# A change to a kernel

A Trainium2 kernel in Tile for eight cores. Each change is traced through the code before it is run; then its result is given, and at the end why.

## The inputs

From the reference program:

~~~python
D_MODEL = 1024
BATCH = 1
SEQ = 512
DEPTH = 2
GRID_W = 64
CTX_LEN = 256
N_MIXERS = 2
N_A = (DEPTH + 1) // 2
N_B = DEPTH // 2
MLA_HEADS = 8
QK_NOPE = 128
QK_ROPE = 64
V_DIM = 128
QK_DIM = QK_NOPE + QK_ROPE
Q_LORA = 384
KV_LORA = 256
ROPE_THETA = 10000.0
Q_BLOCK = 128
GM_CHUNK = 128
GM_GROUPS = 8
GM_HALF = 2 * D_MODEL
GM_GROUP_DIM = GM_HALF // GM_GROUPS
FFN_HIDDEN = 4 * D_MODEL
N_MOD = 6
EPS = 1e-6
kernel_name = "hybrid_mla_gmlp_prefix_dit"
_drawn_inputs = setup_float32
def setup_float32(seed: int = 0) -> dict:
    key = jax.random.key(0)
    ks = jax.random.split(key, 32)
    D = D_MODEL
    def nrm(k, shape, scale):
        return jax.random.normal(k, shape, jnp.float32) * scale
    def gain(k, shape):
        return 1.0 + 0.05 * jax.random.normal(k, shape, jnp.float32)
    return {
        "x": nrm(ks[0], (BATCH, SEQ, D), 1.0),
        "c": nrm(ks[1], (BATCH, D), 1.0),
        "ctx": nrm(ks[2], (BATCH, CTX_LEN, D), 1.0),
        "c_ctx": nrm(ks[3], (D,), 1.0),
        "ada_w": nrm(ks[4], (DEPTH, D, N_MOD * D), 0.5 * D ** -0.5),
        "ada_b": nrm(ks[5], (DEPTH, N_MOD * D), 0.01),
        "norm_mix_g": gain(ks[6], (DEPTH, D)),
        "norm_ffn_g": gain(ks[7], (DEPTH, D)),
        "mla_wq_a": nrm(ks[8], (N_A, D, Q_LORA), D ** -0.5),
        "mla_q_a_norm": gain(ks[9], (N_A, Q_LORA)),
        "mla_wq_b": nrm(ks[10], (N_A, Q_LORA, MLA_HEADS * QK_DIM), Q_LORA ** -0.5),
        "mla_wkv_a": nrm(ks[11], (N_A, D, KV_LORA + QK_ROPE), D ** -0.5),
        "mla_kv_a_norm": gain(ks[12], (N_A, KV_LORA)),
        "mla_wkv_b": nrm(ks[13], (N_A, KV_LORA, MLA_HEADS * (QK_NOPE + V_DIM)), KV_LORA ** -0.5),
        "mla_q_norm": gain(ks[14], (N_A, QK_DIM)),
        "mla_k_norm": gain(ks[15], (N_A, QK_DIM)),
        "mla_wo": nrm(ks[16], (N_A, MLA_HEADS * V_DIM, D), (MLA_HEADS * V_DIM) ** -0.5),
        "gm_w_in": nrm(ks[17], (N_B, D, 2 * GM_HALF), D ** -0.5),
        "gm_ln_g": gain(ks[18], (N_B, GM_HALF)),
        "gm_ln_b": nrm(ks[19], (N_B, GM_HALF), 0.02),
        "gm_ws": nrm(ks[20], (N_B, GM_GROUPS, GM_CHUNK, GM_CHUNK), GM_CHUNK ** -0.5),
        "gm_bs": gain(ks[21], (N_B, GM_GROUPS, GM_CHUNK)),
        "gm_w_out": nrm(ks[22], (N_B, GM_HALF, D), GM_HALF ** -0.5),
        "ffn_w1": nrm(ks[23], (DEPTH, D, FFN_HIDDEN), D ** -0.5),
        "ffn_w2": nrm(ks[24], (DEPTH, FFN_HIDDEN, D), FFN_HIDDEN ** -0.5),
    }
def setup_float32(seed=0):
    import zlib
    import numpy as np
    out = dict(_drawn_inputs(seed))
    spreads = {}
    factors = {'ctx': 5.172,
     'norm_mix_g': 3.273,
     'mla_q_a_norm': 8.0,
     'mla_kv_a_norm': 8.0,
     'mla_q_norm': 8.0,
     'mla_k_norm': 8.0,
     'gm_ln_g': 5.787,
     'gm_ln_b': 25.782,
     'gm_bs': 5.685,
     'norm_ffn_g': 4.388}
    for name, (base, spread) in spreads.items():
        noise = np.random.default_rng([zlib.crc32(name.encode()), seed]).standard_normal(out[name].shape)
        drawn = base * np.exp(spread * noise) if base else spread * noise
        out[name] = __import__('jax').numpy.asarray(drawn.astype(out[name].dtype))
    for name, factor in factors.items():
        out[name] = (out[name] * factor).astype(out[name].dtype)
    return out
def setup_inputs():
    return {k: jnp.asarray(v).astype(jnp.bfloat16) for k, v in setup_float32(0).items()}
~~~

## The kernel

This version passes the check below. Parts that the changes do not touch are left out, as marked.

~~~python
from contextlib import ExitStack
import numpy as np
import concourse.bass as bass
from concourse import mybir
BF = mybir.dt.bfloat16
F16 = mybir.dt.float16
F32 = mybir.dt.float32
I32 = mybir.dt.int32
AF = mybir.ActivationFunctionType
OP = mybir.AluOpType
AX = mybir.AxisListType
EPS = 1e-6
QSC = 1.0 / 16.0
def input_shard_spec():
    a = ("core_a", "core_b", "hbm")
    return {
        "ctx": (None, a, None),
        "c": (None, a),
        "c_ctx": (a,),
        "ada_w": (None, a, None),
        "ffn_w1": (None, None, a),
        "ffn_w2": (None, a, None),
# ... lines 23 to 30 left out
def _rope_table():
    tok = np.arange(512)
    row, col = (tok // 64).astype(np.float32), (tok % 64).astype(np.float32)
    inv = (np.float32(10000.0) ** (-np.arange(0, 32, 2, dtype=np.float32) / 32)).astype(np.float32)
    ar, ac = row[:, None] * inv[None], col[:, None] * inv[None]
    ang = np.concatenate([ar, ar, ac, ac], axis=-1)
    return np.concatenate([np.cos(ang).T, np.sin(ang).T], axis=0).astype(np.float32)
def _const_table():
    import ml_dtypes
    out = np.zeros((128, 384), np.float32)
    out[:, 0:128] = np.eye(128)
    e = np.eye(64)
    out[:, 128:256] = np.block([[e, e], [e, e]])
    p = np.zeros((64, 64))
    for j in range(64):
        p[j ^ 16, j] = 1
    out[0:64, 256:384] = np.concatenate([e, p], axis=1)
    return out.astype(ml_dtypes.bfloat16)
def kernel(tc, ins, outs):
    nc = tc.nc
    V, A, G, PE, SY = nc.vector, nc.scalar, nc.gpsimd, nc.tensor, nc.sync
    rope_d = nc.inline_tensor(_rope_table(), name="rope_tab")
    const_d = nc.inline_tensor(_const_table(), name="const_tab")
    ET = mybir.EngineType
    def dep(inst, on, why):
        tc.add_manual_dep(inst.ins, on.ins.name,
                          mybir.DependencyInfo(mybir.DependencyClass.Sync, mybir.DependencyReason.DATA), reason=why)
    with tc.sbuf_pool(name="wts", bufs=1) as wp, tc.sbuf_pool(name="work", bufs=2) as wk, \
# ... lines 59 to 61 left out
        def T(shape, dt, name):
            return wp.tile(shape, dt, name=name)
        def M(shape, dt, name, bufs=1):
            return mp.tile(shape, dt, name=name, bufs=bufs)
        def W(shape, dt, name):
            return wk.tile(shape, dt, name=name)
        def bank(name="bk"):
            return ps.tile([128, 512], F32, name=name, tag="bank", bufs=4)
        def dbank(name="db"):
            return ps.tile([128, 1024], F32, name=name, tag="dbank", bufs=2)
# ... lines 72 to 80 left out
        hr = [[[T([128, 8, 32, 4], F16, f"hr{i}{s}{h}") for h in range(2)] for s in range(2)] for i in range(2)]
        pr = [[[T([128, 8, 4, 32], BF, f"pr{i}{s}{h}") for h in range(2)] for s in range(2)] for i in range(2)]
        pieces = ((0, 2), (2, 2), (4, 2), (6, 1), (7, 1))
        prq = [T([128, 2, 128 * n], BF, f"prq{q}") for q, (_, n) in enumerate(pieces)]
# ... lines 85 to 88 left out
        shared = [m1r, m2r, m3r, m4r, kvr, kpr, pesr, qr, *orr, wo, f0, *lnr, *prq]
        for grp in (hr, pr):
            for i in range(2):
                for s in range(2):
# ... lines 93 to 106 left out
        def kp(ap):
            return ap.rearrange("(k p) f -> p k f", p=128)
        def col(ap):
            return ap.rearrange("(p o) -> p o", o=1)
        V.memset(pesr[:], 0.0)
        with tc.collective(replica_groups=[list(range(8))], shared_outs=[t[:] for t in shared], sems=46) as cc, \
                tc.manual_schedule(engines={ET.PE, ET.Pool, ET.DVE, ET.Activation, ET.SP}):
            sem_i = [0]
            def bcast(out, in_, repeat=None, rearrange=None, before=None, wait=True):
                if before is None:
                    s, n, outs_ = cc.sems[sem_i[0]], 0, []
                    sem_i[0] += 1
                else:
                    s, n, outs_ = before
                kw = dict(repeat=repeat) if repeat else dict(rearrange=rearrange)
                inc = cc.remote_dma_broadcast_einops(out, in_, remote_sem=s, **kw)
                if not wait:
                    return s, n + inc, outs_ + [out]
                cc.wait_inc(s, n + inc, acquire=outs_ + [out])
            def load(out, in_, gate=None):
                i = SY.dma_start(out=out, in_=in_)
                if gate is not None:
                    dep(i, gate, "load gate")
                return i
# ... lines 131 to 172 left out
            def rstd_act(out, ms, scale):
                A.activation(out, ms, AF.Ln, bias=epsc[:], scale=scale)
                A.activation(out, out, AF.Exp, scale=-0.5)
            def warm(pool, n, w=512):
                p = pool()
                for _ in range(n):
                    PE.matmul(p[:, 0:w], lhsT=onb[:], rhs=one5[:, 0:w], start=True, stop=True)
# ... lines 180 to 193 left out
            pv = ps.tile([128, 1024], BF, name="pv", tag="bank", bufs=4)
# ... lines 195 to 204 left out
            A.activation(f0[0:96, 0, :], xs[:], AF.Square, accum_out=xrs[:])
            A.activation(xrs[:], xrs[:], AF.Ln, bias=epsc[0:96, :], scale=1.0 / 1024)
            A.activation(xrs[:], xrs[:], AF.Exp, scale=-0.5)
            px = ps.tile([128, 8, 96], BF, name="px", tag="bank", bufs=4)
# ... lines 209 to 222 left out
            pv = ps.tile([128, 1024], BF, name="pv", tag="bank", bufs=4)
            warm(bank, 3, 256)
            PE.transpose(pv[:, 0:37], rows[:], idb[0:37, 0:37])
            pv2 = ps.tile([128, 1024], BF, name="pv2", tag="bank", bufs=4)
# ... lines 227 to 236 left out
            def rot_cols(eng, t, base, lo, hi):
                src = t[:, lo:hi, base:base + 64].rearrange("p k (g h i) -> p k g h i", g=2, h=2)
                dst = t[:, lo:hi, base + 64:base + 128].rearrange("p k (g h i) -> p k g h i", g=2, h=2)
                eng.tensor_scalar(dst[:, :, :, 0, :], src[:, :, :, 1, :], -1.0, None, OP.mult)
                eng.tensor_copy(dst[:, :, :, 1, :], src[:, :, :, 0, :])
# ... lines 242 to 251 left out
            for k in range(5, 8):
                A.activation(hT[:, k, 0:64], xr[:, k, 0:64], AF.Identity, bias=m1f[:, k, 0:1], scale=g1f[:, k, 0:1])
                if k == 5:
                    A.activation(hT[:, k, 64:96], xr[:, k, 64:96], AF.Identity, bias=m1f[:, k, 1:2], scale=g1f[:, k, 1:2])
                else:
                    G.tensor_scalar(hT[:, k, 64:96], xr[:, k, 64:96], g1f[:, k, 1:2], m1f[:, k, 1:2], OP.mult, OP.add)
# ... lines 258 to 273 left out
            for k in ko:
                if k == 4:
                    PE.matmul(pg[:, 0:2], lhsT=perm, rhs=gcol[:], start=True, stop=True)
                for t in range(3):
                    PE.matmul(pkv[:, 96 * t:96 * t + 96], lhsT=wa[:, k, 384 + 128 * t:512 + 128 * t],
                              rhs=hT[:, k, :], start=(k == 0 and t == 0), stop=(k == 4 and t == 2))
            gpe = T([128, 2], F32, "gpe")
            V.tensor_copy(gpe[:], pg[:, 0:2])
# ... lines 282 to 291 left out
            def qproj(t):
                for k in range(8):
                    PE.matmul(pq[:, 64 * t:64 * t + 64], lhsT=wa[:, k, 128 * t:128 * t + 128],
                              rhs=hT[:, k, 0:64], start=(k == 0), stop=(k == 7))
# ... lines 296 to 335 left out
                def __init__(self, w, nb, recv, lo, name, alloc):
                    self.w, self.nb, self.recv, self.lo, self.name = w, nb, recv, lo, name
                    self.p = alloc()
                def mms(self, lo, hi):
                    for j in range(lo, hi):
                        PE.matmul(self.p[:, j:j + 1], lhsT=self.w[:, 128 * j:128 * j + 128], rhs=cT[:, 0:1],
                                  start=True, stop=True)
                def send(self):
                    nb, lo = self.nb, self.lo
                    sm = T([128, nb], F32, self.name + "s")
                    V.scalar_tensor_tensor(sm[:], bcol[:, lo:lo + nb], 0.125, self.p[:, 0:nb], OP.mult, OP.add)
                    bcast(self.recv[:], sm[:], repeat="R p f -> S p R f")
            def modsum(nb, recv, name):
                m = T([128, nb], F32, name)
                V.tensor_reduce(out=m[:], in_=recv[:].rearrange("p r f -> p f r"), axis=AX.X, op=OP.add)
                return m
# ... lines 352 to 354 left out
            def ffn_views(t, l):
                w1, w2 = kp(ins["ffn_w1"][l]), kp(ins["ffn_w2"][l])
                tv = t[:, 0:4, :].rearrange("p a b -> p (a b)").rearrange("p (k f) -> p k f", k=8)
                return tv, t[:, 4:8, :], w1, w2
            w10, w20, w1d, w2d = ffn_views(f0, 0)
            def load_w10(j, gate=None):
                load(w10[:, 2 * j:2 * j + 2, :], w1d[:, 2 * j:2 * j + 2, :], gate)
# ... lines 362 to 370 left out
            def load_ada3(j, gate=None):
                load(ada3[:, 1024 * j:1024 * j + 1024], ins["ada_w"][1, :, 1024 * j:1024 * j + 1024], gate)
            def ktok(b, g):
                return kpr[:, :, 32 * g:32 * g + 32] if b == 2 else kvr[:, :, b, 32 * g:32 * g + 32]
# ... lines 375 to 394 left out
            def qmm(s, h):
                for b in range(3):
                    PE.matmul(pq_[s][:, 256 * h:256 * h + 256], lhsT=wqb[:, b, 128 * h:128 * h + 128],
                              rhs=qr[:, :, b, 32 * s:32 * s + 32], start=(b == 0), stop=(b == 2))
# ... lines 399 to 401 left out
            def kstat(g):
                o = slice(256 * g, 256 * g + 256)
                p = pks[:, o] if g < 2 else pk2[:, 0:256]
                PE.matmul(p, lhsT=onb[:], rhs=sqk[:, o], start=True, stop=False)
                PE.matmul(p, lhsT=e0[:], rhs=pesr[:, :, 32 * g:32 * g + 32], start=False, stop=True)
            qmm(0, 0)
            kstat(0)
            kstat(1)
            A.activation(rk[:, kcols[0]], pks[:, kcols[0]], AF.Ln, bias=epsc[:], scale=1.0 / 192)
            qmm(0, 1)
            kstat(2)
            A.activation(rk[:, kcols[1]], pk2[:, 0:256], AF.Ln, bias=epsc[:], scale=1.0 / 192)
            qmm(1, 0)
            qmm(1, 1)
# ... lines 416 to 419 left out
            def qnope(s):
                o = slice(256 * s, 256 * s + 256)
                V.tensor_copy(qn[:, o], pq_[s][:, 0:256])
                G.tensor_tensor(sqn[:, o], qn[:, o], qn[:, o], OP.mult)
            def qrope(s):
                o = slice(256 * s, 256 * s + 256)
                V.tensor_tensor(qp[:, o], pq_[s][:, 256:512], tabq[:, o], OP.mult)
                A.activation(sqp[:, o], pq_[s][0:64, 256:512], AF.Square)
# ... lines 428 to 435 left out
            def scores(t):
                S = dbank()
                for g in range(3):
                    PE.matmul(S[:, 256 * g:256 * g + 256], lhsT=qn[:, 128 * t:128 * t + 128],
                              rhs=kn[:, 256 * g:256 * g + 256], start=True, stop=False)
                    PE.matmul(S[:, 256 * g:256 * g + 256], lhsT=qp[:, 128 * t:128 * t + 128], rhs=ktok(2, g),
                              start=False, stop=True)
                Ss[t] = S
            def top(t):
                Sp = mp.tile([128, 768], F32, name="Sp", bufs=2)
                mx = wk.tile([128, 1], F32, name="mx")
                V.tensor_tensor_reduce(out=Sp[:], in0=Ss[t][:, 0:768], in1=rk[:], scale=1.0, scalar=-3.0e38,
                                       op0=OP.mult, op1=OP.max, accum_out=mx[:])
                nmx = wk.tile([128, 1], F32, name="nmx")
                V.tensor_scalar(nmx[:], mx[:], srq[t // 2][:, t % 2:t % 2 + 1], -1.0, OP.mult, OP.mult)
                Sps[t], nms[t] = Sp, nmx
            def expo(t):
                P = mp.tile([128, 768], F16, name="P", bufs=3)
                sm = M([128, 1], F32, f"sm{t}")
                A.activation(P[:], Sps[t][:], AF.Exp, bias=nms[t][:], scale=srq[t // 2][:, t % 2:t % 2 + 1], accum_out=sm[:])
                Ps[t] = (P, sm)
            def normp(t):
                sm = Ps[t][1]
                V.reciprocal(sm[:], sm[:])
                dgs[t] = M([128, 128], F16, f"dgs{t}")
                if t == 3:
                    A.activation(dgs[t][:], idf[:], AF.Copy, scale=sm[:])
                else:
                    G.tensor_scalar(dgs[t][:], idf[:], sm[:], None, OP.mult)
            def flip(t, pp):
                s, u = divmod(t, 2)
                if u == 0:
                    PTs[s] = mp.tile([128, 6, 256], F16, name="PT", bufs=2)
                for b in range(6):
                    PE.transpose(pp[:, b, :], Ps[t][0][:, 128 * b:128 * b + 128], idf[:])
                return pp
            def values(s):
                po = bank()
                for b in (4, 5, 0, 1, 2, 3):
                    PE.matmul(po[:, 0:256], lhsT=vv[:, b, :], rhs=PTs[s][:, b, :], start=(b == 4), stop=(b == 3))
                return po
            rss = {}
            def scaled(s):
                pb = bank()
                for u in range(2):
                    PE.matmul(pb[:, 128 * u:128 * u + 128], lhsT=onh1[:], rhs=dgs[2 * s + u][:], start=True, stop=True)
                rs = W([128, 256], F32, "rs")
                A.copy(rs[:], pb[:, 0:256])
                rss[s] = rs
            def normed(s, po):
                i = V.tensor_tensor(osb[:, 256 * s:256 * s + 256], po[:, 0:256], rss[s][:], OP.mult)
                bcast(orr[s][:], osb[:, 256 * s:256 * s + 256].rearrange("p (r t) -> p r t", r=8),
                      rearrange="R p S f -> S p R f")
                return i
            pqs = [bank(), bank()]
            srq = [M([128, 2], F32, f"srq{s}") for s in range(2)]
            def qstat(s):
                for t in range(2):
                    o = slice(256 * s + 128 * t, 256 * s + 128 * t + 128)
                    PE.matmul(pqs[s][:, t:t + 1], lhsT=sqn[:, o], rhs=onb[:, 0:1], start=True, stop=False)
                    PE.matmul(pqs[s][:, t:t + 1], lhsT=sqp[:, o], rhs=onb[0:64, 0:1], start=False, stop=True)
                A.activation(srq[s][:], pqs[s][:, 0:2], AF.Ln, bias=epsc[:], scale=1.0 / 192)
                A.activation(srq[s][:], srq[s][:], AF.Exp, bias=lnqs[:], scale=-0.5)
            scores(0)
            qstat(0)
# ... lines 501 to 510 left out
            def vmm(js):
                for j in js:
                    g, h = divmod(j, 2)
                    for b in range(2):
                        PE.matmul(pvs[j // 4][:, 128 * (j % 4):128 * (j % 4) + 128],
                                  lhsT=ckc[:, b, g, 128 * h:128 * h + 128],
                                  rhs=wkvb[:, b, 128:256], start=(b == 0), stop=(b == 1))
# ... lines 518 to 522 left out
            def pbank():
                return ps.tile([128, 6, 128], F16, name="pp", tag="bank", bufs=4)[:]
# ... lines 525 to 538 left out
            pt = ps.tile([128, 2048], F16, name="db", tag="dbank", bufs=2)
# ... lines 540 to 558 left out
            def project1(u, pw, bs):
                for b in bs:
                    for h in range(8):
                        PE.matmul(pw[:, 32 * b:32 * b + 32], lhsT=wo[:, h, 512 * u + 128 * b:512 * u + 128 * b + 128],
                                  rhs=orr[1][:, h, :], start=(h == 0), stop=(h == 7))
            def gated1(u, pw):
                o = slice(4 * u, 4 * u + 4)
                x1t = W([128, 128], F32, "red")[:].rearrange("p (a b) -> p a b", a=4)
                V.tensor_tensor(x1t, pw[:, 0:128].rearrange("p (a b) -> p a b", a=4),
                                m2[:, o].unsqueeze(2).broadcast_to([128, 4, 32]), OP.mult)
                V.tensor_tensor(x1[1][:, o, :], x1t, xT[:, o, 32:64], OP.add)
            def project(s):
                for b in range(8):
                    pw = bank()
                    for h in range(8):
                        PE.matmul(pw[:, 0:32], lhsT=wo[:, h, 128 * b:128 * b + 128], rhs=orr[s][:, h, :],
                                  start=(h == 0), stop=(h == 7))
                    V.scalar_tensor_tensor(x1[s][:, b, :], pw[:, 0:32], m2[:, b:b + 1],
                                           xT[:, b, 32 * s:32 * s + 32], OP.mult, OP.add)
            project(0)
            class Norm:
                def __init__(self, s, x, gain, shift, dst, *pb):
                    self.pb = pb
                    self.s, self.x, self.gain, self.shift, self.dst = s, x, gain, shift, dst
                    self.sq = W([128, 8, 32], BF, "sq")
                def square(self, h):
                    A.activation(self.sq[:, 4 * h:4 * h + 4, :], self.x[:, 4 * h:4 * h + 4, :], AF.Square)
                def xgain(self):
                    self.xg = W([128, 8, 32], F32, "xg")
                    G.tensor_tensor(self.xg[:], self.x[:], self.gain.unsqueeze(2).broadcast_to([128, 8, 32]), OP.mult)
                def rstd_a(self):
                    pn = bk[0](*self.pb)
                    for k in range(8):
                        PE.matmul(pn[:, 0:32], lhsT=onb[:], rhs=self.sq[:, k, :], start=(k == 0), stop=(k == 7))
                    r = W([128, 32], F32, "nr")
                    rstd_act(r[:], pn[:, 0:32], 1.0 / 1024)
                    self.r = r[:]
                def rstd_p1(self):
                    self.pn = pn = bk[0](*self.pb)
                    for k in range(8):
                        PE.matmul(pn[0:32, 0:1], lhsT=self.sq[:, k, :], rhs=onb[:, 0:1], start=(k == 0), stop=(k == 7))
                def rstd_p1b(self):
                    ms = W([32, 1], F32, "ms")
                    V.tensor_scalar(ms[:], self.pn[0:32, 0:1], 1.0 / 1024, EPS, OP.mult, OP.add)
                    rt = W([32, 1], F32, "rt")
                    G.tensor_tensor(rt[:], ms[:], half[0:32, 0:1], OP.pow)
                    self.rt = rt
                def diag(self):
                    self.dg = W([32, 32], F16, "dg")
                    V.tensor_scalar(self.dg[:], idf[0:32, 0:32], self.rt[:], None, OP.mult)
                def rstd_p2(self):
                    PE.matmul(self.pn[:, 64:96], lhsT=onh, rhs=self.dg[:], start=True, stop=True)
                    self.r = self.pn[:, 64:96]
                def send(self, h):
                    lo, n = [(0, 4), (4, 4)][h] if len(self.dst) == 2 else [(0, 2), (2, 2), (4, 4)][h]
                    o = slice(lo, lo + n)
                    xn = W([128, 4, 32], F32, "xn")[:, 0:n, :]
                    V.tensor_tensor(xn, self.xg[:, o, :], self.r.unsqueeze(1).broadcast_to([128, n, 32]), OP.mult)
                    hs = W([128, 32, n], F16, f"hs{lo}{n}")
                    i = V.tensor_tensor(hs[:].rearrange("p t k -> p k t"), xn,
                                        self.shift[:, o].unsqueeze(2).broadcast_to([128, n, 32]), OP.add)
                    bcast(self.dst[h][:].rearrange("p r t k -> p r (t k)"), hs[:].rearrange("p t k -> p (t k)"),
                          repeat="R p f -> S p R f")
                    return i
            def start_norm(n):
                n.square(0)
                n.square(1)
                n.xgain()
            def reduce_v(dst, x, recv, h):
                t = W([128, 128], F32, "red")
                V.tensor_reduce(out=t[:], in_=recv[h][:].rearrange("p r a b -> p (a b) r"), axis=AX.X, op=OP.add)
                V.tensor_tensor(dst[:, 4 * h:4 * h + 4, :].rearrange("p a b -> p (a b)"), t[:],
                                x[:, 4 * h:4 * h + 4, :].rearrange("p a b -> p (a b)"), OP.add)
            def mids(n, x, recv):
                def first():
                    reduce_v(n.x, x, recv, 0)
                    n.square(0)
                def second():
                    reduce_v(n.x, x, recv, 1)
                def third():
                    n.square(1)
                    n.xgain()
                return first, second, third
            shf0, gff0 = m2[:, 8:16], m2[:, 24:32]
            hflat = hr[0][0][0][:].rearrange("p r t k -> p (r t k)")
            hA0 = [hflat[:, 512 * q:512 * q + 512].rearrange("p (r t k) -> p r t k", r=8, t=32) for q in range(2)] + [hr[0][0][1]]
            nA = Norm(0, x1[0], gf[0][:], shf0, hA0)
            start_norm(nA)
            pw0 = bank()
            project1(0, pw0, range(3))
            nA.rstd_a()
            pw1 = bank()
            project1(0, pw0, range(3, 4))
            project1(1, pw1, range(4))
            nA.send(0)
            nA.send(1)
            g = nA.send(2)
            for j in range(1, 4):
                load(w20[:, j:j + 1, :], w2d[:, j:j + 1, :], gate=g if j == 1 else None)
# ... lines 658 to 667 left out
            def bank2(i):
                return pp2.tile([128, 512], F32, name=f"k{i}", tag=f"k{i}", bufs=1)
# ... lines 670 to 673 left out
            def L(shape, dt, name, bufs=1):
                return lp.tile(shape, dt, name=name, bufs=bufs)
# ... lines 676 to 680 left out
            def hview(h, k):
                t, j = (h[k // 4], k % 4) if len(h) == 2 else (h[min(k // 2, 2)], k % 4 if k > 3 else k % 2)
                return t[:, :, :, j].rearrange("p r t -> p (r t)")
            class Out:
                def __init__(self, w, src, nk, gate, dst):
                    self.w, self.src, self.nk, self.gate, self.dst = w, src, nk, gate, dst
                def piece(self, q, banks):
                    b0, nb = pieces[q]
                    n = 128 * nb
                    part = W([128, 2, n], BF, f"pq{q}")
                    ps_ = [bank2(i) for i in banks]
                    two = len(ps_) > 1
                    outs_ = [ps_[a][:, 0:n] if two else ps_[0][:, n * a:n * a + n] for a in range(2)]
                    wq = self.w[:, :, 128 * b0:128 * b0 + n] if b0 < 4 else w2g[:, :, 128 * (b0 - 4):128 * (b0 - 4) + n]
                    kss = [range(0, 2), range(2, 4)] if two else [range(4)]
                    for ks in kss:
                        for a in range(2):
                            for k in ks:
                                PE.matmul(outs_[a], lhsT=self.src[:, k, 128 * a:128 * a + 128], rhs=wq[:, k, :],
                                          start=(k == 0), stop=(k == 3))
                    if b0 < 4:
                        for a in range(2):
                            i = V.tensor_tensor(part[:, a, :], outs_[a], grow[:, 128 * b0:128 * b0 + n], OP.mult)
                    elif two:
                        i = A.copy(part[:, 0, :], outs_[0])
                        V.tensor_copy(part[:, 1, :], outs_[1])
                    else:
                        i = A.copy(part[:].rearrange("p a f -> p (a f)"), ps_[0][:, 0:2 * n])
                    bcast(self.dst[q][:], part[:], rearrange="R (S t) a f -> S (R t) a f")
                    return i
                def mms(self, ps_, h, bbs, ks):
                    for k in ks:
                        for bb in bbs:
                            b = 4 * h + bb
                            PE.matmul(ps_[bb][:, 0:256], lhsT=self.w[:, k, 128 * b:128 * b + 128],
                                      rhs=self.src[:, k, :], start=(k == 0), stop=(k == self.nk - 1))
                def evac(self, ps_, h):
                    part = W([128, 8, 4, 32], BF, f"part{h}")
                    for bb in range(4):
                        b = 4 * h + bb
                        o = part[:, :, bb, :]
                        i = ps_[bb][:, 0:256].rearrange("p (r t) -> p r t", r=8)
                        if bb % 2 == 0:
                            A.activation(o, i, AF.Copy, scale=self.gate[:, b:b + 1])
                        else:
                            last = V.tensor_scalar(o, i, self.gate[:, b:b + 1], None, OP.mult)
                    bcast(self.dst[h][:].rearrange("p r a b -> p r (a b)"), part[:].rearrange("p r a b -> p r (a b)"),
                          rearrange="R p S f -> S p R f")
                    return last
                def half(self, h, banks, hook=None):
                    ps_ = [bank2(i) for i in banks]
                    self.mms(ps_, h, range(4), [0, 1])
                    if self.nk == 4:
                        if hook is not None:
                            hook()
                        for bb in range(4):
                            self.mms(ps_, h, [bb], [2, 3])
                    return self.evac(ps_, h)
                def half_by_tokens(self, h, banks):
                    part = by_tokens(W([128, 8, 4, 32], BF, f"part{h}"))
                    ps_ = [bank2(i) for i in banks]
                    for k in range(self.nk):
                        for a in range(2):
                            PE.matmul(ps_[a][:], lhsT=self.src[:, k, 128 * a:128 * a + 128],
                                      rhs=self.w[:, k, 512 * h:512 * h + 512], start=(k == 0), stop=(k == self.nk - 1))
                    last = V.tensor_copy(part[:, 0, :], ps_[0][:])
                    A.copy(part[:, 1, :], ps_[1][:])
                    bcast(by_tokens(self.dst[h]), part, rearrange="R (S t) a f -> S (R t) a f")
                    return last
                def both(self, banks0, banks1):
                    p0, p1 = [bank2(i) for i in banks0], [bank2(i) for i in banks1[:2]]
                    self.mms(p0, 0, range(4), [0])
                    self.mms(p1, 1, range(2), [0])
                    self.mms(p0, 0, range(4), [1])
                    self.evac(p0, 0)
                    p1 += [bank2(i) for i in banks1[2:]]
                    self.mms(p1, 1, range(2, 4), [0])
                    self.mms(p1, 1, range(4), [1])
                    self.evac(p1, 1)
            s16 = T([128, 16], BF, "s16")
            s16f = W([128, 16], F32, "s16f")
            V.tensor_reduce(out=s16f[:], in_=idb.rearrange("p (r t) -> p t r", r=8), axis=AX.X, op=OP.add)
            V.tensor_copy(s16[:], s16f[:])
            def by_tokens(t):
                return t[:].rearrange("p r a b -> p (r a b)").rearrange("p (a f) -> p a f", a=2)
            def reduce_tokens(dst, x, recv, gate, h, pb):
                p, o = bank2(pb), slice(4 * h, 4 * h + 4)
                for b in range(4):
                    for a in range(2):
                        PE.matmul(p[:, 32 * b + 16 * a:32 * b + 16 * a + 16],
                                  lhsT=by_tokens(recv[h])[:, a, 128 * b:128 * b + 128], rhs=s16[:], start=True, stop=True)
                t = W([128, 4, 32], F32, "redt")
                V.tensor_tensor(t[:], p[:, 0:128].rearrange("p (a b) -> p a b", b=32),
                                gate[:, o].unsqueeze(2).broadcast_to([128, 4, 32]), OP.mult)
                V.tensor_tensor(dst[:, o, :], t[:], x[:, o, :], OP.add)
            def reduce_add(dst, x, recv, h, pb):
                p = bank2(pb)
                for r in range(8):
                    PE.matmul(p[:, 0:128], lhsT=idb, rhs=recv[h][:, r, :, :].rearrange("p a b -> p (a b)"),
                              start=(r == 0), stop=(r == 7))
                V.tensor_tensor(dst[:, 4 * h:4 * h + 4, :].rearrange("p a b -> p (a b)"), p[:, 0:128],
                                x[:, 4 * h:4 * h + 4, :].rearrange("p a b -> p (a b)"), OP.add)
            def ffn_in(w1, h, banks, mid=None, early=None, by_half=False, late=None):
                hid = W([128, 4, 256], BF, "hid")
                p = [bank2(i) for i in banks]
                def mms(m, kh, ks=None):
                    for k in ks or range(4 * kh, 4 * kh + 4):
                        PE.matmul(p[m][:, 0:256], lhsT=w1[:, k, 128 * m:128 * m + 128], rhs=hview(h, k),
                                  start=(k == 0), stop=(k == 7))
                def evac(m):
                    rl = wk.tile([128, 256], F16, name=f"rl{m % 2}", bufs=1)
                    o, i = rl[:], p[m][:, 0:256]
                    if by_half:
                        o = o.rearrange("p (a r t) -> p r a t", a=2, r=8)
                        i = i.rearrange("p (r a t) -> p r a t", a=2, r=8)
                    A.activation(o, i, AF.Relu)
                    if m < 2:
                        A.activation(hid[:, m, :], rl[:], AF.Square)
                    else:
                        V.tensor_tensor(hid[:, m, :], rl[:], rl[:], OP.mult)
                if mid is not None:
                    mid[0]()
                for ks in [range(4)] if len(h) == 2 else [range(2), range(2, 4)]:
                    for m in range(4):
                        mms(m, 0, ks)
                if early is not None:
                    early()
                for m in range(2):
                    mms(m, 1)
                evac(0)
                if mid is not None:
                    mid[1]()
                evac(1)
                mms(2, 1)
                evac(2)
                if late is not None:
                    late()
                mms(3, 1)
                evac(3)
                if mid is not None:
                    mid[2]()
                return hid
            x2 = [T([128, 8, 32], F32, f"x2{s}") for s in range(2)]
            x3 = [T([128, 8, 32], F32, f"x3{s}") for s in range(2)]
            gin = kp(ins["gm_w_in"][0, :, bass.ds(pid * 256, 256)])
            gin2 = kp(ins["gm_w_in"][0, :, bass.ds(pid * 256 + 2048, 256)])
            gates = []
            def send_b():
                nB.rstd_a()
                nB.send(0)
                gates.append(nB.send(1))
            hidA = ffn_in(w10, hA0, (4, 5, 6, 7), early=send_b)
            g = gates[0]
            load(wsr[:], ins["gm_ws"][0, 0], gate=g)
            load(bst[1:2, :], ins["gm_bs"][0])
            load(lbt[0:1, :], ins["gm_ln_b"][:])
            load(lng[:], ins["gm_ln_g"][:].broadcast_to([128, 256]))
            load(win[:, :, 256:512], gin2)
            m3 = modsum(24, m3r, "m3")
            gm = T([128, 8], F32, "gmg")
            V.scalar_tensor_tensor(gm[:], m3[:, 8:16], 1.0, mixg[1], OP.add, OP.mult)
            outA = Out(w20, hidA, 4, gff0, pr[0][0])
            load(win[:, :, 0:256], gin, gate=outA.half(0, (1, 2, 3, 0)))
            g = outA.half(1, (4, 5, 6, 7))
            for j in range(2):
                load(ada4[:, 1536 * j:1536 * j + 1536], ins["ada_w"][1, :, 3072 + 1536 * j:4608 + 1536 * j],
                     gate=g if j == 0 else None)
            load(wout[:], kp(ins["gm_w_out"][0]))
            def load_f1(j, g):
                for i in (2 * j, 2 * j + 1):
                    if i < 4:
                        load(w11[:, 2 * i:2 * i + 2, :], w1e[:, 2 * i:2 * i + 2, :], gate=g)
                    else:
                        load(w21[:, i - 4:i - 3, :], w2e[:, i - 4:i - 3, :], gate=g)
            nA = Norm(0, x2[0], gm[:], m3[:, 0:8], hr[1][0], 0)
            hidB = ffn_in(w10, hr[0][1], (0, 1, 2, 3), mids(nA, x1[0], pr[0][0]))
            wsT = T([128, 128], F16, "wsT")
            brr = T([128, 128], F16, "brr")
            bll = T([128, 256], F16, "bll")
            outB = Out(w20, hidB, 4, gff0, pr[0][1])
            def send_norm(n):
                n.rstd_a()
                n.send(0)
                n.send(1)
            def norm_and_spatial():
                send_norm(nA)
                pws = pp2.tile([128, 1024], BF, name="k1", tag="k1", bufs=1)
                PE.transpose(pws[:, 0:128], wsr[:], idb)
                A.copy(wsT[:], pws[:, 0:128])
            load_f1(0, outB.half(0, (4, 5, 6, 7), norm_and_spatial))
            V.memset(brr[:], 0.0)
            V.memset(bll[:], 0.0)
            V.tensor_copy(bll[0:2, :], lbt[:])
            V.tensor_copy(brr[0:2, :], bst[:])
            outB.half(1, (2, 3, 0, 1))
            prw = bank2(4)
            PE.matmul(prw[0:1, 0:128], lhsT=onh1[:, 0:1], rhs=wsT[:], start=True, stop=True)
            V.tensor_copy(brr[0:1, :], prw[0:1, 0:128])
            A.preload_act_table_set("gelu_and_others")
            epsl = T([128, 1], F32, "epsl")
            V.memset(epsl[:], 2048.0 * EPS)
            class Gmlp:
                def __init__(self, s, pv, pu, px):
                    self.pvb, self.pub, self.pxb = pv, pu, px
                    self.s, self.h = s, hr[1][s]
                    self.uu = L([128, 512], BF, "uu", 2)
                def u(self, c, ks=range(8)):
                    if c == 0:
                        self.pu = bank2(self.pub)
                    o = slice(256 * c, 256 * c + 256)
                    for k in ks:
                        PE.matmul(self.pu[:, o], lhsT=win[:, k, 128 * c:128 * c + 128],
                                  rhs=hview(self.h, k), start=(k == 0), stop=(k == 7))
                    if ks[-1] == 7:
                        A.activation(self.uu[:, o], self.pu[:, o], AF.Gelu)
                def v(self, split):
                    pv_ = [bank2(i) for i in self.pvb]
                    gv = L([128, 2, 256], F16, "gv", 2)
                    st = W([128, 4], F32, "st")
                    junk = L([128, 256], F16, "junk", 2)
                    self.vg = L([128, 2, 256], F16, "vg", 2)
                    for n, ks in split:
                        for k in ks:
                            PE.matmul(pv_[n][:, 0:256], lhsT=hview(self.h, k)[:, 128 * n:128 * n + 128],
                                      rhs=win[:, k, 256:512], start=(k == 0), stop=(k == 7))
                    for n in range(2):
                        A.activation(gv[:, n, :], pv_[n][:, 0:256], AF.Gelu, accum_out=st[:, n:n + 1])
                        last = V.tensor_tensor_reduce(out=junk[:], in0=gv[:, n, :], in1=gv[:, n, :], scale=1.0,
                                               scalar=EPS * 256, op0=OP.mult, op1=OP.add, accum_out=st[:, 2 + n:3 + n])
                    bcast(lnr[self.s][:], st[:], repeat="R p f -> S p R f")
                    for n in range(2):
                        V.tensor_tensor(self.vg[:, n, :], gv[:, n, :], lng[:], OP.mult)
                    return last
                def bias(self):
                    self.pmx = [bank2(i) for i in self.pxb]
                    for c in range(2):
                        for n in range(2):
                            PE.matmul(self.pmx[c][:, 128 * n:128 * n + 128],
                                      lhsT=bll[:, 128 * c:128 * c + 128], rhs=brr[:],
                                      start=(n == 0), stop=False)
                def norm(self, other):
                    tot = W([128, 4], F32, "tot")
                    i = V.tensor_reduce(out=tot[:], in_=lnr[self.s][:].rearrange("p r f -> p f r"), axis=AX.X, op=OP.add)
                    if self.s == 0:
                        load_f1(2, i)
                    ng = W([128, 2], F32, "lsq")
                    V.scalar_tensor_tensor(ng[:], tot[:, 0:2], -1.0 / 2048, tot[:, 0:2], OP.mult, OP.mult)
                    var = W([128, 2], F32, "var")
                    for n in range(2):
                        V.scalar_tensor_tensor(var[:, n:n + 1], tot[:, 2 + n:3 + n], ng[:, n:n + 1], epsl[:], OP.add, OP.max)
                    rst = W([128, 2], F32, "rst")
                    G.tensor_tensor(rst[:], var[:], half[:], OP.pow)
                    mn = W([128, 2], F32, "mn")
                    V.tensor_scalar(mn[:], tot[:, 0:2], -1.0 / 2048, None, OP.mult)
                    other.rstd_p1b()
                    self.vn = L([128, 2, 256], F16, "vnc", 2)
                    V.scalar_tensor_tensor(self.vn[:, 0, :], lng[:], mn[:, 0:1], self.vg[:, 0, :], OP.mult, OP.add)
                    V.tensor_scalar(self.vn[:, 1, :], lng[:], mn[:, 1:2], None, OP.mult)
                    self.ws = L([128, 2, 128], F16, "wss", 2)
                    for n in range(2):
                        V.tensor_scalar(self.ws[:, n, :], wsT[:], rst[:, n:n + 1], 2048.0 ** 0.5, OP.mult, OP.mult)
                    other.diag()
                def mix(self, c):
                    if c == 0:
                        self.pd = L([128, 2, 256], BF, "prod", 2)
                    for n in range(2):
                        o = self.pmx[c][:, 128 * n:128 * n + 128]
                        for v in [self.vn] if n == 0 else [self.vg, self.vn]:
                            PE.matmul(o, lhsT=v[:, n, 128 * c:128 * c + 128], rhs=self.ws[:, n, :], start=False,
                                      stop=(n == 1 and v is self.vn))
                    o, m, u = self.pd[:, c, :], self.pmx[c][:, 0:256], self.uu[:, 256 * c:256 * c + 256]
                    if self.s == 0:
                        o = o.rearrange("p (a r t) -> p r a t", a=2, r=8)
                        m, u = [i.rearrange("p (r a t) -> p r a t", a=2, r=8) for i in (m, u)]
                    V.tensor_tensor(o, m, u, OP.mult)
            gg = m3[:, 16:24]
            ga, gb = Gmlp(0, (5, 6), 7, (1, 2)), Gmlp(1, (4, 6), 0, (2, 3))
            halves = [(0, range(4)), (1, range(4)), (0, range(4, 8)), (1, range(4, 8))]
            reduce_v(x2[1], x1[1], pr[0][1], 0)
            load_f1(1, ga.v(halves))
            ga.u(0)
            reduce_add(x2[1], x1[1], pr[0][1], 1, 4)
            nB = Norm(1, x2[1], gm[:], m3[:, 0:8], hr[1][1], 0)
            start_norm(nB)
            ga.u(1, range(4))
            ga.bias()
            nB.rstd_p1()
            ga.u(1, range(4, 8))
            ga.norm(nB)
            mod4 = Modulation(ada4, 24, m4r, 72, "m4", lambda: bank2(3))
            mod4.mms(0, 14)
            ga.mix(0)
            ga.mix(1)
            nB.rstd_p2()
            nB.send(0)
            mod4.mms(14, 24)
            mod4.send()
            nB.send(1)
            outA = Out(wout, ga.pd, 2, gg, pr[1][0])
            outA.half_by_tokens(0, (4, 5))
            load_f1(3, outA.half_by_tokens(1, (1, 2)))
            m4 = modsum(24, m4r, "m4")
            V.scalar_tensor_tensor(gf[1][:], m4[:, 8:16], 1.0, ffng[1], OP.add, OP.mult)
            gb.v(halves)
            reduce_tokens(x3[0], x2[0], pr[1][0], gg, 0, 5)
            reduce_tokens(x3[0], x2[0], pr[1][0], gg, 1, 7)
            nA = Norm(0, x3[0], gf[1][:], m4[:, 0:8], hr[0][0], 1)
            start_norm(nA)
            gb.u(0)
            nA.rstd_p1()
            gb.bias()
            gb.u(1, range(6))
            gb.norm(nA)
            gb.mix(0)
            gb.u(1, range(6, 8))
            nA.rstd_p2()
            nA.send(0)
            gb.mix(1)
            nA.send(1)
            gff1 = m4[:, 16:24]
            gdg = L([128, 8, 128], BF, "gdg")
            grow = L([128, 1024], BF, "grow")
            w2g = L([128, 4, 512], BF, "w2g")
            for b in range(8):
                G.tensor_scalar(gdg[:, b, :], idb, gff1[:, b:b + 1], None, OP.mult)
            sel = L([128, 2, 32], BF, "sel")
            G.memset(sel[:], 0.0)
            outB = Out(wout, gb.pd, 2, gg, pr[1][1])
            outB.both((4, 5, 6, 7), (2, 0, 3, 1))
            A.preload_act_table_set("natural_log_exp_and_others")
            nB = Norm(1, x3[1], gf[1][:], m4[:, 0:8], hr[0][1], 4)
            def gate_rows():
                for h, b in ((1, 0), (0, 5)):
                    p = bank2(b)
                    PE.matmul(p[:], lhsT=onb[:], rhs=gdg[:, 4 * h:4 * h + 4, :].rearrange("p b f -> p (b f)"),
                              start=True, stop=True)
                    A.copy(grow[:, 512 * h:512 * h + 512], p[:])
            hidA = ffn_in(w11, hr[0][0], (4, 5, 6, 7), mids(nB, x2[1], pr[1][1]))
            outA = Out(w21, hidA, 4, gff1, pr[0][0])
            outA.half(0, (0, 1, 2, 3), lambda: send_norm(nB))
            outA.half(1, (5, 6, 7, 4))
            gate_rows()
            for k in range(4):
                G.tensor_tensor(w2g[:, k, :], w21[:, k, 512:1024], grow[:, 512:1024], OP.mult)
            xhi = L([128, 8, 32], BF, "xhi")
            G.tensor_copy(xhi[:], x3[1][:])
            for a in range(2):
                G.tensor_copy(sel[:, a, 16 * a:16 * a + 16], s16[:])
            def store(s, lo, hi, gate=None):
                i = SY.dma_start(out=outs[0][0, 256 * s:256 * s + 256, lo:hi].rearrange("(r p) f -> p r f", p=32),
                                 in_=outr[s][0:32, :, lo:hi])
                if gate is not None:
                    dep(i, gate, "store gate")
            def tokens(s, xf, lo, n, eng, pb):
                pf = pp2.tile([32, n, 128], BF, name=f"k{pb}", tag=f"k{pb}", bufs=1)
                for b in range(n):
                    PE.transpose(pf[:, b, :], xf[:, lo + b, :], idb)
                of = wk.tile([32, 128 * n], BF, name=f"of{n}{lo}", bufs=1)
                i = eng(of[:], pf[:].rearrange("p a b -> p (a b)"))
                bcast(outr[s][0:32, :, 128 * lo:128 * lo + 128 * n], of[:], repeat="R p f -> S p R f")
                return i
            xf = [T([128, 8, 32], BF, "xf0")]
            hidB = ffn_in(w11, hr[0][1], (1, 2, 3, 0), [lambda: reduce_v(xf[0], x3[0], pr[0][0], 0),
                                          lambda: reduce_v(xf[0], x3[0], pr[0][0], 1), lambda: None],
                           by_half=True, late=lambda: tokens(0, xf[0], 0, 4, A.copy, 4))
            outB = Out(w21, hidB, 4, gff1, prq)
            tokens(0, xf[0], 4, 4, A.copy, 5)
            store(0, 0, 512)
            outB.piece(0, (6, 7))
            store(0, 512, 768, outB.piece(1, (0, 1)))
            store(0, 768, 1024, outB.piece(2, (2, 3)))
            outB.piece(3, (4,))
            outB.piece(4, (5, 1))
            def final_start(q, b):
                p, (b0, nb) = bank2(b), pieces[q]
                for j in range(nb):
                    PE.matmul(p[0:32, 128 * j:128 * j + 128], lhsT=xhi[:, b0 + j, :], rhs=idb,
                              start=(j == 0), stop=False)
                return p
            def final(q, p, eng, **kw):
                b0, nb = pieces[q]
                n = 128 * nb
                for a in range(2):
                    PE.matmul(p[0:32, 0:n], lhsT=sel[:, a, :], rhs=prq[q][:, a, :], start=False, stop=(a == 1))
                of = wk.tile([32, n], BF, name=f"off{q}", bufs=1)
                i = eng(of[:], p[0:32, 0:n])
                return i, bcast(outr[1][0:32, :, 128 * b0:128 * b0 + n], of[:], repeat="R p f -> S p R f", **kw)
            for q, b in enumerate((6, 7, 0)):
                final(q, final_start(q, b), A.copy)
            p3, p4 = final_start(3, 4), final_start(4, 5)
            g, half_sent = final(3, p3, V.tensor_copy, wait=False)
            store(1, 0, 256, g)
            store(1, 256, 512)
            final(4, p4, A.copy, before=half_sent)
            store(1, 512, 768)
            store(1, 768, 1024)
~~~

## The check

Each version is built for the chip and then run in the instruction-level simulator with its race detector on. The run must end, and the outputs must be finite and agree with the reference within bounds. A version can fail by a data race, a semaphore race, a deadlock, NaN or inf, wrong values, a read of memory that it has not written, or a refusal by the build. The simulator fills memory that was never written with NaN and refuses most reads of bytes that still belong to an earlier tile. Tile gives a tile its slot at its first write; tiles of one tag take their slots in the order in which the code first writes them, while other ready work may be reordered; a deadlock over slots is found when the kernel is built.

## Change 1, to the kernel above

~~~diff
--- before.py
+++ after.py
@@ -893,7 +893,7 @@
                                   rhs=hview(self.h, k), start=(k == 0), stop=(k == 7))
                     if ks[-1] == 7:
                         A.activation(self.uu[:, o], self.pu[:, o], AF.Gelu)
-                def v(self, split):
+                def v(self, split, hook=None):
                     pv_ = [bank2(i) for i in self.pvb]
                     gv = L([128, 2, 256], F16, "gv", 2)
                     st = W([128, 4], F32, "st")
@@ -903,6 +903,8 @@
                         for k in ks:
                             PE.matmul(pv_[n][:, 0:256], lhsT=hview(self.h, k)[:, 128 * n:128 * n + 128],
                                       rhs=win[:, k, 256:512], start=(k == 0), stop=(k == 7))
+                    if hook is not None:
+                        hook()
                     for n in range(2):
                         A.activation(gv[:, n, :], pv_[n][:, 0:256], AF.Gelu, accum_out=st[:, n:n + 1])
                         last = V.tensor_tensor_reduce(out=junk[:], in0=gv[:, n, :], in1=gv[:, n, :], scale=1.0,
@@ -981,15 +983,19 @@
             load_f1(3, outA.half_by_tokens(1, (1, 2)))
             m4 = modsum(24, m4r, "m4")
             V.scalar_tensor_tensor(gf[1][:], m4[:, 8:16], 1.0, ffng[1], OP.add, OP.mult)
-            gb.v(halves)
-            reduce_tokens(x3[0], x2[0], pr[1][0], gg, 0, 5)
-            reduce_tokens(x3[0], x2[0], pr[1][0], gg, 1, 7)
             nA = Norm(0, x3[0], gf[1][:], m4[:, 0:8], hr[0][0], 1)
-            start_norm(nA)
-            gb.u(0)
+            def reduce_a(h, pb):
+                reduce_tokens(x3[0], x2[0], pr[1][0], gg, h, pb)
+                nA.square(h)
+            gb.v(halves, lambda: reduce_a(0, 5))
+            gb.u(0, range(4))
+            reduce_a(1, 7)
+            nA.xgain()
+            gb.u(0, range(4, 8))
+            gb.bias()
+            gb.u(1, range(4))
             nA.rstd_p1()
-            gb.bias()
-            gb.u(1, range(6))
+            gb.u(1, range(4, 6))
             gb.norm(nA)
             gb.mix(0)
             gb.u(1, range(6, 8))
~~~

### Trace

1. The diff, in order.
 - Hunk 1: `v(self, split, hook=None)`, signature only.
 - Hunk 2: `hook()` is called in `v` after the matmul loops into `pv_` and before the `Gelu` activations.
 - Hunk 3: `nA = Norm(0, x3[0], ...)` moves ahead of `gb.v`. `reduce_a(h, pb)` pairs `reduce_tokens` with `nA.square(h)`. Half 0 uses bank tag k5 inside `v`; half 1 uses k7 between two pieces of `gb.u(0, ...)`, whose bank tag is k0. `xgain` follows half 1, `gb.bias()` (k2, k3) moves ahead of `nA.rstd_p1()` (k1), and `gb.u(1, ...)` is split 0-3, 4-5, 6-7 where it was 0-5, 6-7.

2. The hook's default. `ga.v(halves)` passes no hook, so `hook is not None` is false and that call is as before. `gb.v(halves, lambda: reduce_a(0, 5))` runs the hook once, after 16 matmuls into k4 and k6.

3. `nA` built earlier. The constructor only takes `self.sq = W([128, 8, 32], BF, "sq")`, and a tile has its slot from its first write. The operands `gf[1]` and `m4[:, 0:8]` are produced by the two lines just above the new position. `reduce_a` is defined after `nA` and called later, so the name is bound. Nothing is read too early.

4. The hook's receive. `reduce_tokens(x3[0], x2[0], pr[1][0], gg, 0, 5)` reads `pr[1][0][0]`. Its sender, `outA.half_by_tokens(0, (4, 5))`, calls `bcast` before `gb.v`, as does half 1. Could the earlier read make cores wait on each other? On each core both sends stand ahead of this read in every engine's program order, and neither needs `lnr[1]`, the broadcast now issued after the hook. No cycle across cores follows. The hook calls no `bcast`, so `sem_i` hands out the same semaphores in the same order.

5. Banks of the reductions. The previous k5 tile is the second bank of `outA.half_by_tokens(0, (4, 5))`, last read by `A.copy(part[:, 1, :], ps_[1][:])`, earlier in program order. k7 was `ga`'s `pu`, last read by the `Gelu` of `ga.u(1, range(4, 8))`, also earlier. Each matmul in `reduce_tokens` has `start=True, stop=True` and writes 16 columns, 128 in all, which `p[:, 0:128]` then reads. The bits cleared by each start do not matter, because nothing there accumulates.

6. Scalar and vector neighbours. `nA.square(0)` now stands before the two `Gelu` activations and reads `x3[0][:, 0:4, :]`, which `reduce_tokens` half 0 has written. `square(1)` reads 4:8 after half 1, and `xgain` reads all of `x3[0]` after both. Squares also stood between Gelu activations before, at `start_norm(nB)` between `ga.v` and later `ga.u` work. The producers precede the readers in each case.

7. The split of `gb.u(0)`. The method holds:
 `if c == 0:`
 `self.pu = bank2(self.pub)`
 This test looks at `c`, not at the first k. Does the second call take another tile? First call, `u(0, range(4))`: `self.pu` is tile X, tag k0, `bufs=1`. k=0 runs with `start=True` into `X[:, 0:256]`; k=1, 2, 3 accumulate; `stop` is never true. `ks[-1]` is 3, so no Gelu reads X. Second call, `u(0, range(4, 8))`: `c == 0` again, so `self.pu = bank2(0)` makes tile Y of the same tag. k=4 runs with `start=(k == 0)` false, and so do 5, 6 and 7, the last with `stop=True`. `ks[-1] == 7`, so Gelu reads `Y[:, 0:256]`. Y is therefore accumulated into without any start of its own.

8. Did an earlier split do this? `ga.u(0)` has the default `range(8)`, and the old `gb.u(0)` likewise. `ga.u(1, range(4))` followed by `ga.u(1, range(4, 8))` has c=1 and keeps `self.pu`. Splitting c=0 is new here.

9. Could it hang over the slot? k0 has one slot. X's accessors are the four matmuls of the first call, all earlier on the tensor queue than Y's first write. X can be released after k=3, and Y's k=4 write can then take the slot. `reduce_a(1, 7)` between them uses k7. No wait runs backwards.

10. What k=4 does to the bytes. Y occupies the same 2 KiB bank that X had. X's k=0 matmul cleared that bank's bits and set those of columns 0:256 on all four quadrants; nothing between writes k0. The Trainium skill, PSUM page, states that a matmul without `first_mm` adds where the bit is set and overwrites where it is clear. The bits are set, so k=4 adds to the stored sum, which means that the stored value is taken in. Those stored bytes were written under X, and Y has written none of them. The simulator follows the written-bits and refuses most reads of bytes that still belong to an earlier tile.

11. Compare a start-less write that is harmless. `bias` writes n=1 columns 128:256 with `start=False`, but n=0's start in the same tile cleared the bank's bits, so n=1 overwrites and takes in nothing old. In `mix` the accumulation goes onto bytes that `bias` wrote in the same `pmx` tile. Neither case resembles k=4 on Y, where set bits lead to another tile's data.

12. The other possible reading of step 10. If an accumulating matmul counts only as a write, the physical sum is X's four products plus Y's four, the right one for `u`, and Gelu would read correct values. Values would be wrong only if the handover of the slot changed the bytes. The printed lines do not settle how the tracker books an accumulation, but the add does depend on the old bytes.

13. The remaining moves. `gb.bias()` on k2 and k3 follows `half_by_tokens(1, (1, 2))` and `mod4.send()`, which read those banks last. k1 for `rstd_p1` was the other bank of `half_by_tokens(1, ...)`, copied out before. `gb.u(1, range(4))` has c=1: k=0 with `start=True` clears the bits of Y's bank after the c=0 group has ended, with data kept for the Gelu. Ranges 0-3, 4-5 and 6-7 cover k once each, and the Gelu runs at 7. `nA.rstd_p1()` precedes `gb.norm(nA)`, which calls `rstd_p1b`, so `pn` exists by then.

14. Weighing. One fault stands: `self.pu` is taken anew in the middle of an accumulation, so the k=4 matmul adds onto data of a released tile on every schedule. The likely first report is a refused read of another tile's bytes, at `gb.u(0, range(4, 8))`. A pass remains possible if the accumulation is not treated as a read, since the physical sum survives. The moved reductions and the bank reuse are expected to hold.

Verdict before the run: it reads memory that it has not written, or goes out of bounds (chance of passing: 20 in 100).

### Result

The version read memory that it had not written, or went out of bounds.

~~~text
concourse.bass_interp.WorkerFailure: Worker process crashed during simulation: 2 (exit code 1), 3 (exit code 1), 6 (exit code 1), 8 (exit code 1)
Worker 2 raised RuntimeError: Attempt to read data for psum tensor k0_1522 (id: 100) accessed memory that's potentially conflicting with
- k0_1502 (line 669, id: 98)
(The other workers' errors are in this exception's `raised`, and on stderr.)
~~~

## Trying a fix

Step 7 found this fault: `if c == 0:` runs `self.pu = bank2(self.pub)` in both parts of `gb.u(0, ...)`. The message's `k0_1522` is tile Y and `k0_1502` tile X of tag k0, made at line 669, and the refused access is the k=4 accumulation. The bank must be taken only with k=0.

~~~diff
--- before.py
+++ after.py
@@ -886,5 +886,5 @@
                     self.uu = L([128, 512], BF, "uu", 2)
                 def u(self, c, ks=range(8)):
-                    if c == 0:
+                    if c == 0 and ks[0] == 0:
                         self.pu = bank2(self.pub)
                     o = slice(256 * c, 256 * c + 256)
~~~

Both parts of `gb.u(0, ...)` now use one k0 tile, so k=4 to 7 add onto bytes the same tile wrote, and the `Gelu` reads the full sum. Unsplit calls start at 0 and are unchanged; c=1 calls keep `self.pu`. The tile stays live across `reduce_a(1, 7)`, which uses k7 only. The remaining risk is a second fault in the moved reductions or banks, hidden so far by the crash; steps 5 and 13 speak against it. Chance of passing: 88 in 100.

The patched version passed the check.

The run confirms that keeping `self.pu` for the second part closes the refused read, and that no second fault lay behind it in the check; the patched version was not run on a chip. The patch removes the tile's second taking, which is what the check refuses. With the single k0 slot the matmuls use the same bank and form the same sum as before, so it would not change what a chip computes. It gives up nothing: the split of `gb.u(0, ...)`, the hook and the moved reductions all remain. `gb.u(0, ...)` is the only c=0 call that is split, so no other place needs the mend.

## Why change 1 failed

The Trainium skill's PSUM page gives the deciding rule: a matmul without `first_mm` adds where the written bit is set, so it takes in the stored value. Before the change, each c=0 call ran all eight k in one call, and the split calls had c=1, which keeps `self.pu`.

On a chip, the single k0 slot gives both tiles the same bank. No printed line writes k0 between the calls, and VectorE and ScalarE writes would not change the bits. The physical sum would be the intended one, so only the checker objects here (not run).

The trace in hindsight. The forecast was right. Steps 7 and 10 decided it, and both hold. The doubt in step 12, whether the tracker counts an accumulating matmul as a read, is settled: the message says "Attempt to read data for psum tensor", and had k=4 to 7 counted as writes alone, the Gelu would have read bytes that the second tile itself had written. Step 14 allowed a pass on that open doubt; the result removes it. The reordered reductions, the earlier `gb.bias()` and the split of `gb.u(1, ...)`, which the trace cleared, are untouched by the repair, and the patched version passed with them.

To carry over. When a matmul group is split over several calls of a helper, check that the PSUM tile is taken once for the whole group, no later than its `start=True` matmul. When a tile is taken again midway, with one slot the next matmul adds onto a released tile's bytes, and with more slots it may land in another bank.
